# A change to a kernel

A Trainium2 kernel in raw Bass. Each change is traced through the code before it is run; then its result is given, and at the end why.

## The inputs

From the reference program:

~~~python
D_MODEL = 1024
BATCH = 1
SEQ = 512
DEPTH = 2
GRID_W = 64
CTX_LEN = 256
N_MOD = 9
FFN_DIM = 256 * ((8 * D_MODEL // 3 + 255) // 256)
SSD_P = 64
SSD_HEADS = D_MODEL // SSD_P
SSD_DI = SSD_HEADS * SSD_P
SSD_G = 2
SSD_N = 128
D_CONV = 5
CONV_CH = SSD_DI + 2 * SSD_G * SSD_N
CHUNK = 128
MLA_DN = 128
MLA_DR = 64
MLA_DV = 128
MLA_HEADS = D_MODEL // MLA_DV
MLA_Q_RANK = 3 * D_MODEL // 8
MLA_KV_RANK = D_MODEL // 4
GQA_HD = 64
GQA_HQ = D_MODEL // GQA_HD
GQA_HKV = GQA_HQ // 4
GQA_REP = GQA_HQ // GQA_HKV
WINDOW = 128
QBLK = 128
ROPE_BASE = 10000.0
EPS = 1e-6
N_EVEN = (DEPTH + 1) // 2
N_ODD = DEPTH // 2
_E0 = SSD_DI
_E1 = _E0 + CONV_CH
_E2 = _E1 + 2 * SSD_HEADS
_E3 = _E2 + MLA_Q_RANK
_E4 = _E3 + MLA_KV_RANK
E_SPLITS = [_E0, _E1, _E2, _E3, _E4]
E_IN = _E4 + MLA_DR
MIX_E = SSD_DI + MLA_HEADS * MLA_DV
O_SPLITS = [GQA_HQ * GQA_HD, GQA_HQ * GQA_HD + GQA_HKV * GQA_HD]
O_IN = GQA_HQ * GQA_HD + 2 * GQA_HKV * GQA_HD
F32 = jnp.float32
~~~

The reference program's inputs, by name, type and shape:

~~~text
x: float32 [1, 512, 1024]
c: float32 [1, 1024]
ctx: float32 [1, 256, 1024]
c_ctx: float32 [1024]
w_mod: float32 [2, 1024, 9216]
b_mod: float32 [2, 9216]
w_ff1_in: float32 [2, 1024, 5632]
w_ff1_out: float32 [2, 2816, 1024]
w_ff2_in: float32 [2, 1024, 5632]
w_ff2_out: float32 [2, 2816, 1024]
w_in_e: float32 [1, 1024, 3296]
conv_w: float32 [1, 5, 1536]
conv_b: float32 [1, 1536]
dt_bias: float32 [1, 2, 16]
a_log: float32 [1, 2, 16]
d_skip: float32 [1, 16]
ssd_norm: float32 [1, 1024]
mla_qa_norm: float32 [1, 384]
w_qb: float32 [1, 384, 1536]
mla_kv_norm: float32 [1, 256]
w_kvb: float32 [1, 256, 2048]
mla_qn_norm: float32 [1, 128]
mla_qr_norm: float32 [1, 64]
mla_kn_norm: float32 [1, 128]
mla_kr_norm: float32 [1, 64]
w_out_e: float32 [1, 2048, 1024]
w_in_o: float32 [1, 1024, 1536]
gqa_q_norm: float32 [1, 64]
gqa_k_norm: float32 [1, 64]
sink: float32 [1, 16]
w_out_o: float32 [1, 1024, 1024]
~~~

## The kernel

This version passes the check below. Parts that the changes do not touch are left out, as marked.

~~~python
from contextlib import ExitStack
import numpy as np
import concourse.bass as bass
from concourse import mybir
F32 = mybir.dt.float32
F32R = mybir.dt.float32r
ACT = mybir.ActivationFunctionType
ALU = mybir.AluOpType
AX = mybir.AxisListType.X
P = 128
D = 1024
DB = D // P
SEQ, CTX = 512, 256
T = SEQ + CTX
# ... lines 15 to 19 left out
NT = T // P
# ... lines 21 to 23 left out
MH, DN, DR, DV = 8, 128, 64, 128
QH, KVH, HD = 16, 4, 64
PART = (8, 8, 6)
RING = 4
SLOT = 8 * P
C_ID, C_ONE, C_BLK, C_UF, C_UB, C_TF, C_TB, C_MP, C_MN, C_SW, C_COS, C_SIN = (
# ... lines 30 to 33 left out
VB_MOD, VB_SSD, VB_QA, VB_KV, VB_QN, VB_KN, VB_QR, VB_KR, VB_GQ, VB_GK, VB_CB, VB_N = (
# ... lines 35 to 65 left out
def head_norm_items():
    items = []
    for i in range(3):
        items.append(dict(kind="qa", i=i, start=i == 0, stop=i == 2, rope=False, t=T))
    for i in range(2):
        items.append(dict(kind="ckv", i=i, start=i == 0, stop=i == 1, rope=False, t=T))
    items.append(dict(kind="kr", i=0, start=True, stop=True, rope=True, t=T))
    for kind, n, rope in (("qn", MH, False), ("kn", MH, False), ("qr", MH // 2, True)):
        for i in range(n):
            items.append(dict(kind=kind, i=i, start=True, stop=True, rope=rope, t=T))
    n_even = len(items)
    for i in range(2):
        items.append(dict(kind="gk", i=i, start=True, stop=True, rope=True, t=T))
    for i in range(8):
        items.append(dict(kind="gq", i=i, start=True, stop=True, rope=True, t=SEQ))
    norms = ropes = 0
    for it in items:
# ... lines 83 to 87 left out
def build(nc, a, out):
    items, n_even = head_norm_items()
    norms_to = lambda m: sum(x["stop"] for x in items[:m])
    ropes_to = lambda m: sum(x["rope"] for x in items[:m])
    with ExitStack() as ctx:
        def sb(name, cols):
            return ctx.enter_context(nc.sbuf_tensor(name, [P, cols], F32))
        def sem(name):
            return ctx.enter_context(nc.semaphore(name))
        ps = ctx.enter_context(nc.psum_tensor("ps", [P, 4096], F32))
# ... lines 98 to 109 left out
        def bank(b, c0=0, c1=512):
            return ps[:, 512 * b + c0:512 * b + c1]
        h_sb = sb("h_sb", DB * T)
        arena = -(-nc.sbuf_base // 32) * 32
        def at(name, first, cols, dt=F32):
            return nc.alloc_sbuf_tensor_at(name, [P, cols], dt, offset=arena + 4 * first)
# ... lines 116 to 133 left out
        kn, vt = at("kn", 0, 8 * T), at("vt", 8 * T, NT * D)
        qn, qr, kr = at("qn", 16 * T, 8 * T), at("qr", 32 * T, 4 * T), at("kr", 37 * T, T)
        kr1, rope_t = at("kr1", 36 * T, T), at("rope_t", H0 + 6 * T, SEQ)
        o_hi, o_lo = at("o_hi", 16 * T, 8 * T, F32R), at("o_lo", 24 * T, 8 * T, F32R)
        xs, z, bc = at("xs", 16 * T, 8 * T), at("z", 24 * T, 8 * T), at("bc", 32 * T, 4 * T)
        PADC = T + 8
        pad, cv = at("pad", 36 * T, 2 * PADC), at("cv", 36 * T + 2 * PADC, 2 * PADC)
        dtw = at("dtw", 36 * T + 4 * PADC, 5 * T)
        btok, ee, gg = at("btok", 8 * T, NT * 256), at("ee", 10 * T, 3072), at("gg", 14 * T, 1536)
        st, xdt = at("st", 36 * T, 5120), at("xdt", 36 * T + 5120, 2048)
# ... lines 144 to 150 stand in the diff
        ring = sb("ring", RING * SLOT)
        cst = sb("cst", C_ALL)
        va, vb, vc = sb("va", VA_N), sb("vb", VB_N), sb("vc", VC_N)
        mod = sb("mod", 6 * 48)
        sc, ct = sb("sc", 16), sb("ct", 16)
        small = sb("small", 64)
# ... lines 157 to 162 stand in the diff
        u_hi, u_lo, hid_hi, hid_lo, hid_f, sqn = (blocks_(x) for x in (u_hi, u_lo, hid_hi, hid_lo, hid_f, sqn))
        sqh, rsh, prob, probT = (blocks_(x) for x in (sqh, rsh, prob, probT))
# ... lines 165 to 170 stand in the diff
        acc, rsn, kr, kr1 = acc[:, :], rsn[:, :], kr[:, :], kr1[:, :]
        def c_(at, n=P):
            return cst[:, at:at + n]
        ident, ones, blk64 = c_(C_ID), c_(C_ONE), c_(C_BLK)
        eps = small[:, 0:1]
        dtb, alog, aexp = small[0:32, 1:2], small[0:32, 2:3], small[0:32, 3:4]
        xin = u_sb[:, :].rearrange("p (n d) -> p n d", d=D)
# ... lines 178 to 180 left out
        gv, btok = (x[:, :].rearrange("p (n d) -> p n d", d=256) for x in (gv, btok))
# ... lines 182 to 193 left out
        const_in, x_in, rows_in = sem("const_in"), sem("x_in"), sem("rows_in")
        w_full = [sem(f"w_full{i}") for i in range(RING)]
        w_used = sem("w_used")
        eps_set = sem("eps_set")
        vec_t, vec_done, sc_done = sem("vec_t"), sem("vec_done"), sem("sc_done")
        xt_done, h_loaded = sem("xt_done"), sem("h_loaded")
        c_in = sem("c_in")
        m_full = [sem("m_full0"), sem("m_full1")]
        m_came = [sem(f"m_came{i}") for i in range(8)]
        m_used, m_mm, mod_raw, mod_done = sem("m_used"), sem("m_mm"), sem("mod_raw"), sem("mod_done")
        n_sq, n_ss, n_ln, n_rs, n_t, n_u = (sem("n_" + s) for s in ("sq", "ss", "ln", "rs", "t", "u"))
        n_lo, n_ac = sem("n_lo"), sem("n_ac")
        u_kept, u_back, kr_two = sem("u_kept"), sem("u_back"), sem("kr_two")
        hn_hi, hn_lo, at_oh, y_rnd, y_low = sem("hn_hi"), sem("hn_lo"), sem("at_oh"), sem("y_rnd"), sem("y_low")
        w_split_hi, w_split_lo = sem("w_split_hi"), sem("w_split_lo")
        f_silu, f_prod, f_hi, f_lo = sem("f_silu"), sem("f_prod"), sem("f_hi"), sem("f_lo")
        o_res = sem("o_res")
# ... lines 211 to 218 stand in the diff
        a_exp = sem("a_exp")
        tk_dt, tk_dtc, tk_x, tk_xc, tk_b, tk_bc = (sem("tk_" + s) for s in ("dt", "dtc", "x", "xc", "b", "bc"))
        dc_mm, dc_exp, dc_w = sem("dc_mm"), sem("dc_exp"), sem("dc_w")
        s_xw, s_mm, s_dec, s_st = sem("s_xw"), sem("s_mm"), sem("s_dec"), sem("s_st")
        g_mm, g_done = sem("g_mm"), sem("g_done")
        y_xdt, y_r, y_seg, y_exp, y_m, y_mm, y_out = (sem("y_" + s) for s in ("xdt", "r", "seg", "exp", "m", "mm", "out"))
        m_z, m_sq, m_ss, m_ln, m_rs, m_y = (sem("m_" + s) for s in ("z", "sq", "ss", "ln", "rs", "y"))
        out_t, out_c, out_st = sem("out_t"), sem("out_c"), sem("out_st")
# ... lines 227 to 232 left out
        w_ino, w_outo = rk(a["w_in_o"][0]), rk(a["w_out_o"][0])
        def slot(s, k, m=P):
            return ring[:, s * SLOT:s * SLOT + k * m].rearrange("p (k m) -> p k m", m=m)
# ... lines 236 to 253 left out
        def block(w, k0, k, c0, m=P):
            return lambda s: [(slot(s, k, m), w[:, k0:k0 + k, bass.ds(c0, m)])]
        OUT = [(w_oute, 8, 8, T, 1, (o_hi, o_lo)), (w_oute, 0, 8, T, 1, (y_hi, y_lo)), (w_outo, 0, 8, SEQ, 4, (go_hi, go_lo))]
# ... lines 257 to 283 left out
        def sync_out(f, r):
            w, k0, nk = OUT[r][:3]
# ... lines 286 to 294 left out
        for name, count in [(x, 0) for x in ff_names(0)] + [
                ("even", n_even), ("v_e", 2), (("out", R_MLA), 0), ("proj", 21), (("out", R_SSD), 0)] + [
                (x, 0) for x in ff_names(1) + ff_names(2)] + [
                ("odd", len(items) - n_even), ("v_o", 2), (("out", R_GQA), 0)] + [(x, 0) for x in ff_names(3)]:
            BASE[name] = n_
            if name[0] == "ffi":
                count = 2 * PART[name[2]]
            if name[0] == "out":
# ... lines 303 to 309 stand in the diff
            transfers += here
            n_ += count
        LANDED = []
        for i in range(n_):
            LANDED.append(transfers[i] + (LANDED[i - RING] if i >= RING else 0))
        FH = {(i_f, part): FB * i_f + sum(PART[:part]) for i_f in range(4) for part in PARTS}
# ... lines 316 to 320 left out
        for i, it in enumerate(items):
# ... lines 322 to 335 left out
        def dve_split(dve, n, i=0):
# ... lines 337 to 340 left out
            dve.tensor_tensor(w_lo[:, b:b + WIDE[n]], ring[:, s:s + WIDE[n]], w_hi[:, b:b + WIDE[n]],
                              ALU.subtract).then_inc(w_split_lo, 1)
        def three_products(pe, p, n, k, hi, lo, t, start, stop, whole=False):
# ... lines 344 to 367 left out
        def act_square(act, n, d):
# ... lines 369 to 373 left out
            else:
                first = 6 * (n - 1)
                if d < 2:
                    act.wait_ge(n_ss, 7 + n)
                    if first:
                        act.wait_ge(n_ac, first)
                else:
                    act.wait_ge(n_ac, first + max(1, d - 2))
            act.activation(sqn[:, d % 2, :t], h[:, d, :t], ACT.Square).then_inc(n_sq, 1)
        def pool_squares(pool, n):
            t = NORM_T[n]
            for d in range(1, DB - 1):
# ... lines 386 to 388 left out
                pool.tensor_tensor(acc[:, :t], sqn[:, 0, :t] if d == 1 else acc[:, :t], sqn[:, d % 2, :t],
                                   ALU.add).then_inc(n_ac, 1)
        def act_norm(act, n):
# ... lines 392 to 399 left out
            act.activation(rsn[:, :t], pair(3, t), ACT.Ln, bias=eps, scale=1.0 / D).then_inc(n_ln, 1)
            act.wait_ge(n_ln, n + 1)
            act.activation(rsn[:, :t], rsn[:, :t], ACT.Exp, scale=-0.5).then_inc(n_rs, 1)
            for d in range(DB):
                act_shift(act, n, NORM_RUN[n], d)
        def act_shift(act, n, run, d):
            t = NORM_T[n]
            act.wait_ge(n_t, 8 * run + d + 1)
            for t0, t1, s in SEGS:
                if t0 < t:
                    x = act.activation(u_hi[:, d, t0:t1], hid_f[:, d % 2, t0:t1], ACT.Identity,
                                       bias=mod_group(n)[:, 0, d, s:s + 1])
# ... lines 412 to 495 left out
        def m_add(dve, w, k, slot_):
            for s in range(2):
                at_, by = m_sum[:, D * (2 * slot_ + s):D * (2 * slot_ + s) + D], sc[:, 2 * k + s:2 * k + s + 1]
# ... lines 499 to 519 left out
        def pe_mod(pe, x, slot_, used, first=4):
            pe.wait_ge(m_used, used)
            q = x[1]
            for d in range(DB):
                for s in range(2):
                    c0 = 16 * q + 2 * d + s
# ... lines 526 to 528 left out
        def dve_mod(dve, x, slot_, first=4):
# ... lines 530 to 629 left out
        def dve_ffi(dve, i_f, part):
            pieces = PIECES.get((i_f, part))
            t, n, b = FF_T[i_f], BASE["ffi", i_f, part], FH[i_f, part]
            rounds = PART[part]
# ... lines 634 to 641 left out
            def body(i):
                for jj in range(2):
# ... lines 644 to 657 left out
                    if not isinstance(j, int) or j >= 0:
                        dve.wait_ge(f_hi, i * 2 + (b + jj))
                        d = (lambda x: x[:, j:j + 1, :t] if isinstance(j, int) else x[:, bass.ds(j, 1), :t])
                        dve.tensor_tensor(d(hid_lo), hid_f[:, q:q + 1, :t], d(hid_hi), ALU.subtract).then_inc(f_lo, 1)
# ... lines 662 to 669 left out
        def act_out(act, r):
            w, k0, nk, t, g, src = OUT[r]
# ... lines 672 to 680 left out
        def dve_out_ff(dve, r):
# ... lines 682 to 684 left out
            for x in range(DB if last else DB + 2):
                if x < DB:
                    dve_split(dve, b + x)
                if x == 0:
                    dve.wait_ge(w_used, b)
                    dve.wait_ge(f_silu, FH[i_f, part] + nk)
                    dve_prod(dve, q, t).then_inc(f_prod, 1)
                if x == 1:
                    dve.wait_ge(f_hi, FH[i_f, part] + nk)
                    dve.tensor_tensor(hid_lo[:, nk - 1, :t], hid_f[:, q, :t], hid_hi[:, nk - 1, :t],
                                      ALU.subtract).then_inc(f_lo, 1)
# ... lines 696 to 705 left out
        def pe_out(pe, r):
            w, k0, nk, t, g, src = OUT[r]
            ff = r >= 3
            if ff:
                pe.wait_ge(f_lo, FH[src] + nk - 1)
            mods = MODS.get(src, []) if ff and r not in NORM_BY else []
            hi, lo = (hid_hi, hid_lo) if ff else src
            for d in range(DB):
# ... lines 714 to 717 left out
                for k in range(nk):
                    if ff and d == 0 and k == nk - 1:
                        pe.wait_ge(f_lo, FH[src] + nk)
# ... lines 721 to 726 left out
        def dve_residual(dve, r, d):
# ... lines 728 to 730 left out
            for t0, t1, s in SEGS if whole else ((0, HALF, 0), (HALF, SEQ, 0), (SEQ, T, 1)):
                if t0 < t:
                    x = dve.scalar_tensor_tensor(out=h[:, d, t0:t1],
                                                 in0=pair(d % 2)[:, t0:t1] if whole else ps_at(d % 2, t0, t1),
                                                 scalar=mod_group(g)[:, 2, d, s:s + 1],
                                                 in1=h[:, d, t0:t1], op0=ALU.mult, op1=ALU.add)
            x.then_inc(o_res, 1)
        def dve_out(dve, r):
            b = BASE["out", r]
            for d in range(DB):
                if d + 2 < DB:
                    dve_split(dve, b + d + 2)
                dve_residual(dve, r, d)
        GAIN = {"qn": VB_QN, "kn": VB_KN, "qr": VB_QR, "kr": VB_KR, "gq": VB_GQ, "gk": VB_GK}
# ... lines 745 to 750 stand in the diff
            return vb[:, k:k + 1]
        def item_chunk(it):
            kind, i = it["kind"], it["i"]
            if kind == "qa":
                return block(w_ine, 0, 8, QA0 + P * i)
            if kind == "ckv":
                return block(w_ine, 0, 8, CKV0 + P * i)
            if kind == "kr":
                return lambda s: [(slot(s, 8)[:, :, 64 * e:64 * e + 64], w_ine[:, :, KR0:KR0 + DR]) for e in range(2)]
            if kind == "qn":
                return block(w_qb, 0, 3, i * (DN + DR))
            if kind == "kn":
                return block(w_kvb, 0, 2, i * (DN + DV))
            if kind == "gk":
                return block(w_ino, 0, 8, QH * HD + P * i)
            if kind == "qr":
# ... lines 767 to 775 stand in the diff
        def sync_items(f, m0, m1):
            for m in range(m0, m1):
                f.put(item_chunk(items[m]))
        def pe_items(pe, m0, m1, norm_n):
            base = BASE["even" if m0 == 0 else "odd"]
            for q in range(m0, m1 + 2):
                if q < m1:
                    it = items[q]
                    nk, hi, lo = item_in(it)
                    if q == m0:
# ... lines 786 to 797 left out
                    elif q > m0 + 1:
                        pe.wait_ge(hn_raw, q - 1)
                        if it["kind"] in ("qn", "qr", "kn"):
                            pe.wait_ge(hn_lo, 2 if it["kind"] == "kn" else 1)
                        pe.wait_ge(w_split_lo, base + q - m0 + 1)
# ... lines 803 to 807 left out
                if m0 <= m < m1:
# ... lines 809 to 812 left out
                    if it["start"] and it["norm"] > 0:
                        pe.wait_ge(hn_ln, it["norm"])
                    w = blk64 if WIDTH[it["kind"]] == 64 else ones
                    for c0 in range(0, it["t"], 512):
                        c1 = min(it["t"], c0 + 512)
# ... lines 818 to 820 left out
                if m0 <= m < m1 and items[m]["rope"]:
                    it = items[m]
                    pe.wait_ge(hn_n, it["norm"] + 1)
                    if it["nrope"] > 0:
                        pe.wait_ge(hn_sin, it["nrope"])
                    pe.matmul(bank(6), c_(C_SW), dst_of(it)[:, 0:SEQ], start=True, stop=True).then_inc(hn_rp, 1)
        def act_items(act, m0, m1, base):
            act.preload_act_table_set(LN_EXP)
            for q in range(m0, m1 + 1):
                if q < m1:
                    it = items[q]
                    t = it["t"]
                    act.wait_ge(w_used, base + q - m0 + 1)
# ... lines 834 to 841 left out
                    act.activation(dst, src, ACT.Identity, scale=gain_of(it)).then_inc(hn_raw, 1)
                m = q - 1
                if m0 <= m and items[m]["stop"]:
# ... lines 845 to 847 left out
                    if nn >= 2:
                        act.wait_ge(hn_n, nn - 1)
                    act.activation(rsh[:, nn % 2, :t], pair(2, t), ACT.Ln, bias=eps,
                                   scale=1.0 / WIDTH[it["kind"]]).then_inc(hn_ln, 1)
                    act.wait_ge(hn_ln, nn + 1)
                    act.activation(rsh[:, nn % 2, :t], rsh[:, nn % 2, :t], ACT.Exp, scale=-0.5).then_inc(hn_rs, 1)
                    if it["kind"] in ("qa", "ckv"):
                        act.wait_ge(hn_n, nn + 1)
                        x, hi = (qa, qa_hi) if it["kind"] == "qa" else (ckv, ckv_hi)
# ... lines 857 to 868 left out
        def dve_head_norm(dve, m):
            it = items[m]
            t, nn, kind = it["t"], it["norm"], it["kind"]
# ... lines 872 to 876 left out
            x.then_inc(hn_n, 1)
            if kind in ("qa", "ckv"):
                dve.wait_ge(hn_hi, nn + 1)
                full, hi, lo = (qa, qa_hi, qa_lo) if kind == "qa" else (ckv, ckv_hi, ckv_lo)
# ... lines 881 to 883 left out
        def dve_rope(dve, it):
            nr = it["nrope"]
            d, tmp = dst_of(it)[:, 0:SEQ], rope_t[:, :]
            dve.wait_ge(hn_rp, nr + 1)
            if nr:
                dve.wait_ge(hn_fin, nr)
            dve.tensor_tensor(tmp, cst[:, C_SIN:C_SIN + SEQ], bank(6), ALU.mult).then_inc(hn_sin, 1)
            dve.tensor_tensor(d, d, cst[:, C_COS:C_COS + SEQ], ALU.mult).then_inc(hn_cos, 1)
            dve.wait_ge(hn_sin, nr + 1)
            dve.wait_ge(hn_cos, nr + 1)
            x = dve.tensor_tensor(d, d, tmp, ALU.add)
            x.then_inc(hn_fin, 1)
            if it["kind"] == "kr":
                dve.memset(kr1[0:64, :], 0.0).then_inc(kr_two, 1)
                dve.wait_ge(hn_fin, nr + 1)
                dve.tensor_copy(kr1[64:128, :], kr[64:128, :]).then_inc(kr_two, 1)
                dve.wait_ge(kr_two, 2)
                dve.memset(kr[64:128, :], 0.0).then_inc(kr_two, 1)
# ... lines 902 to 914 left out
        def pe_v_e(pe):
            for half in range(2):
                n = BASE["v_e"] + half
                pe.wait_ge(w_split_lo, n + 1)
                for i in range(NT):
# ... lines 920 to 922 left out
                    elif q == 0:
                        pe.wait_ge(hn_raw, n_even)
# ... lines 925 to 927 left out
                    mm.then_inc(w_used if i == NT - 1 else v_mm, 1)
        def pe_v_o(pe):
            pe.wait_ge(hn_raw, len(items))
            pe.wait_ge(hn_ln, norms_to(len(items)))
# ... lines 932 to 943 left out
        def dve_v_e(dve):
            dve.wait_ge(u_kept, 32 * DB)
            for half in range(2):
                for i in range(NT):
# ... lines 948 to 951 left out
                    dve.tensor_copy(vt[:, i, 512 * half:512 * half + 512], bank((half * NT + i) % 4)).then_inc(v_done, 1)
                dve_split(dve, BASE["out", R_MLA] + half)
        def dve_v_o(dve):
            for i in range(NT):
# ... lines 956 to 959 left out
                dve.tensor_copy(gv[:, i, :], bank(i, 0, 256)).then_inc(v_done, 1)
        units = []
        for hh in range(MH):
            e = 64 * (hh % 2)
            for qt in range(NT):
                q0 = P * qt
                keys = [(0, SEQ), (SEQ, T)] if qt < 4 else [(SEQ, T)]
                sco = []
                at = 0
                for part in range(2):
                    for k0, k1 in keys:
                        lhs, rhs = ((qn[:, hh, q0:q0 + P], kn[:, hh, k0:k1]),
                                    (qr[:, hh // 2, q0:q0 + P], (kr, kr1)[hh % 2][:, k0:k1]))[part]
# ... lines 973 to 1010 stand in the diff
                    x = units[q]
                    if q - u0 >= 2:
                        pe.wait_ge(at_ex, q - 1)
                    for lhs, rhs, c0, start, stop in x["sc"]:
                        mm = pe.matmul(pair(q % 2, 1024)[:, c0:c0 + rhs.shape[-1]], lhs, rhs, start=start, stop=stop)
                    mm.then_inc(at_sc, 1)
                i = q - 2
                if u0 <= i < u1:
                    pe.wait_ge(at_pn, i + 1)
                    if i > u0:
                        pe.wait_ge(at_pt, i)
                    nb = units[i]["n"] // P
                    for k in range(nb):
                        mm = pe.transpose(pair(2)[:, P * k:P * k + P], prob[:, i % 3, P * k:P * k + P], ident)
                    mm.then_inc(at_tr, 1)
                i = q - 3
                if u0 <= i < u1:
                    x = units[i]
                    pe.wait_ge(at_pt, i + 1)
                    if i - u0 >= 2:
                        pe.wait_ge(at_o, i - 1)
                    for k, v in enumerate(x["v"]):
                        mm = pe.matmul(bank(6 + i % 2)[x["o"]:x["o"] + x["m"], 0:P], v, probT[:, i % 2, P * k:P * k + P],
                                       start=k == 0, stop=k == len(x["v"]) - 1)
                    mm.then_inc(at_pv, 1)
        def act_attend(act, u0, u1):
            for q in range(u0, u1 + 3):
                if q < u1:
                    x = units[q]
                    act.wait_ge(at_nm, q + 1)
                    if q >= 3:
                        act.wait_ge(at_tr, q - 2)
# ... lines 1043 to 1051 stand in the diff
                    act.wait_ge(at_pv, i + 1)
                    act.copy(x["out"][0], bank(6 + i % 2)[x["o"]:x["o"] + x["m"], 0:P]).then_inc(at_oh, 1)
                i = q - 2
                if u0 <= i < u1:
                    act.wait_ge(at_tr, i + 1)
                    if i >= 2:
                        act.wait_ge(at_pv, i - 1)
                    n = units[i]["n"]
                    act.copy(probT[:, i % 2, :n], pair(2, n)).then_inc(at_pt, 1)
        def dve_attend(dve, u0, u1):
            for q in range(u0, u1 + 3):
                if q < u1:
# ... lines 1064 to 1092 stand in the diff
                    dve.tensor_scalar(prob[:, i % 3, :x["n"]], prob[:, i % 3, :x["n"]], ri, None,
                                      ALU.mult).then_inc(at_pn, 1)
                i = q - 3
                if u0 <= i < u1:
                    x = units[i]
# ... lines 1098 to 1103 stand in the diff
            for i in range(12):
                f.put(block(w_ine, 0, 8, XBC0 + P * i))
            for i in range(8):
                f.put(block(w_ine, 0, 8, Z0 + P * i))
        def pe_proj(pe):
            pe.wait_ge(o_res, RES[R_MLA] + 8)
            for q in range(len(PJ)):
# ... lines 1111 to 1119 left out
        def act_proj(act):
            b = BASE["proj"]
            for q in range(len(PJ) + 1):
                if q < len(PJ):
                    kind, i = PJ[q]
# ... lines 1125 to 1127 left out
                    if kind == "dt":
                        act.activation(dtw[:, 0, :], pair(0)[0:32, :], ACT.Identity, bias=dtb).then_inc(pj_ev, 1)
                    elif kind == "c":
# ... lines 1131 to 1134 left out
                        act.copy(pad[:, i % 2, 2:2 + SEQ], pair(q % 4)[:, 0:SEQ]).then_inc(cv_pad, 1)
                        act.copy(pad[:, i % 2, 4 + SEQ:4 + T], pair(q % 4)[:, SEQ:T]).then_inc(pj_ev, 1)
                    else:
                        act.activation(two(z[:, i, :]), halves(q % 4), ACT.Silu).then_inc(pj_ev, 1)
                if q >= 2 and PJ[q - 1][0] == "c":
# ... lines 1140 to 1142 left out
                    bias = vb[:, VB_CB + i:VB_CB + i + 1]
                    act.activation(dst[:, 0:SEQ], cv[:, i % 2, 0:SEQ], ACT.Silu, bias=bias)
                    act.activation(dst[:, SEQ:T], cv[:, i % 2, 2 + SEQ:2 + T], ACT.Silu, bias=bias).then_inc(cv_out, 1)
# ... lines 1146 to 1149 left out
            act.activation(dtw[:, 1, :], dtw[:, 1, :], ACT.Exp, scale=-1.0).then_inc(dt_exp, 1)
            act.wait_ge(dt_exp, 1)
            act.activation(dtw[:, 2, :], dtw[:, 1, :], ACT.Ln, bias=1.0).then_inc(dt_ln, 1)
            act.activation(aexp, alog, ACT.Exp).then_inc(a_exp, 1)
        def dve_proj(dve):
            dve.wait_ge(at_o, n_mla)
# ... lines 1156 to 1164 left out
            for i in range(len(PJ) - 2):
# ... lines 1166 to 1173 left out
                for tap in range(5):
                    w = vc[:, 12 * tap + i:12 * tap + i + 1]
                    if tap:
                        dve.wait_ge(cv_tap, 5 * i + tap)
                        dve.scalar_tensor_tensor(out=y, in0=pad[:, i % 2, tap:tap + n], scalar=w, in1=y,
                                                 op0=ALU.mult, op1=ALU.add).then_inc(cv_tap, 1)
                    else:
                        dve.tensor_scalar(y, pad[:, i % 2, 0:n], w, None, ALU.mult).then_inc(cv_tap, 1)
            dve.wait_ge(dt_ln, 1)
            dve.scalar_tensor_tensor(out=dtw[:, 3, :], in0=dtw[:, 0, :], scalar=0.0, in1=dtw[:, 2, :],
                                     op0=ALU.max, op1=ALU.add).then_inc(dt_dt, 1)
            dve.wait_ge(dt_dt, 1)
            dve.wait_ge(a_exp, 1)
            dve.tensor_scalar(dtw[:, 4, :], dtw[:, 3, :], aexp, -1.0, ALU.mult, ALU.mult).then_inc(dt_da, 1)
# ... lines 1188 to 1210 left out
        def dve_turn(dve):
            dve.wait_ge(tk_dt, 1)
            dve.tensor_copy(dtk_all, bank(0, 0, 384)).then_inc(tk_dtc, 1)
# ... lines 1214 to 1216 left out
            for c2 in range(3):
                dve.wait_ge(tk_b, c2 + 1)
                dve.tensor_copy(btok_all[:, 512 * c2:512 * c2 + 512], bank(6 + c2 % 2)).then_inc(tk_bc, 1)
            dve.wait_ge(dc_exp, 1)
            dve.tensor_tensor(wdt[:, 0], dec[:, 0:96].rearrange("p (c h) -> p c h", c=NT), dtk[:, 0, :, 0:16], ALU.mult)
            dve.tensor_tensor(wdt[:, 1], dec[:, 96:192].rearrange("p (c h) -> p c h", c=NT), dtk[:, 0, :, 16:32],
                              ALU.mult).then_inc(dc_w, 1)
# ... lines 1224 to 1319 left out
        def pe_y(pe, g):
            for v in range(12 * g, 12 * g + 13):
# ... lines 1322 to 1334 left out
                if w >= 12 * g:
# ... lines 1336 to 1342 left out
                    for pp in range(2):
                        for eo in range(2):
                            i = 2 * pp + eo
                            at = bank(6 + w % 2)[64 * eo:64 * eo + 64, P * pp:P * pp + P]
# ... lines 1347 to 1461 left out
        def _(sp):
# ... lines 1463 to 1515 left out
            sp.wait_ge(out_st, 16 * (SEQ // P))
        @block_.tensor
        def _(pe):
# ... lines 1519 to 1523 left out
            pe.wait_ge(x_in, 16 * NT)
# ... lines 1525 to 1539 left out
            pe.wait_ge(hn_fin, ropes_to(n_even))
            pe.wait_ge(kr_two, 3)
            pe.wait_ge(hn_n, norms_to(n_even))
            pe_attend(pe, 0, n_mla)
            pe.wait_ge(at_o, n_mla)
# ... lines 1545 to 1552 left out
            pe_merge(pe)
            pe_out(pe, R_SSD)
            for i_f in (1, 2):
                pe_norm(pe, FF_NORM[i_f])
                pe_ff(pe, i_f)
            pe_norm(pe, 4)
            pe_items(pe, n_even, len(items), 4)
# ... lines 1560 to 1567 stand in the diff
            for n in range(SEQ // P):
                if n >= 2:
                    pe.wait_ge(out_c, 2 * (n - 1))
                for d in range(DB):
                    if n == 0:
                        pe.wait_ge(o_res, RES[R_FF(3, 2)] + d + 1)
                    mm = pe.transpose(pair(2 + n % 2, 1024)[:, P * d:P * d + P], h[:, d, P * n:P * n + P], ident)
                mm.then_inc(out_t, 1)
        @block_.scalar
        def _(act):
# ... lines 1578 to 1581 left out
            for n, (v, rn) in enumerate(((va, VA_N), (vb, VB_N), (vc, VC_N))):
                act.copy(v[:, :], bank(7)[:, P * n:P * n + rn]).then_inc(vec_done, 1)
            for d in range(DB):
                act.wait_ge(xt_done, d + 1)
                act.copy(h[:, d, :], pair(d % 2)).then_inc(h_loaded, 1)
# ... lines 1587 to 1600 left out
            act_y(act, 1)
            act_merge(act)
            act_out(act, R_SSD)
            for i_f in (1, 2):
                act_norm(act, FF_NORM[i_f])
                act_ff(act, i_f)
            act_norm(act, 4)
# ... lines 1608 to 1614 stand in the diff
            for n in range(SEQ // P):
                act.wait_ge(out_t, n + 1)
                act.wait_ge(w_used, n_)
                act.copy(xin[:, n, 0:512], pair(2 + n % 2, 1024)[:, 0:512]).then_inc(out_c, 1)
                act.copy(xin[:, n, 512:1024], pair(2 + n % 2, 1024)[:, 512:1024]).then_inc(out_c, 1)
        @block_.vector
        def _(dve):
# ... lines 1622 to 1640 left out
            dve_merge(dve)
            dve_out(dve, R_SSD)
            for i_f in (1, 2):
                dve_norm(dve, FF_NORM[i_f])
                dve_ff(dve, i_f)
            dve_norm(dve, 4)
            dve_items(dve, n_even, len(items))
# ... lines 1648 to 1654 stand in the diff
        @block_.gpsimd
        def _(pool):
            pool_mod_first(pool)
            for part in PARTS:
                pool_mod(pool, 0, part)
            pool_squares(pool, 1)
            pool_keep(pool)
            pool_fetch(pool)
            for g in range(2):
                pool_states(pool, g)
                pool_y(pool, g)
            pool_merge(pool)
            pool_squares(pool, 2)
            for part in PARTS:
                pool_mod(pool, 1, part)
            pool_squares(pool, 3)
# ... lines 1671 to 1676 stand in the diff
          "mla_kv_norm", "w_kvb", "mla_qn_norm", "mla_qr_norm", "mla_kn_norm", "mla_kr_norm", "w_out_e",
          "w_in_o", "gqa_q_norm", "gqa_k_norm", "sink", "w_out_o"]
def kernel(**inputs):
    import concourse.bacc as bacc
    from concourse.bass_utils import run_bass_kernel_spmd
    nc = bacc.Bacc("TRN2", target_bir_lowering=False, num_devices=1)
    arrays = {"shape_constants": shape_constants()}
# ... lines 1684 to 1693 left out
~~~

## The check

Each version is built for the chip and then run in the instruction-level simulator with its race detector on. The run must end, and the outputs must be finite and agree with the reference within bounds. A version can fail by a data race, a semaphore race, a deadlock, NaN or inf, wrong values, a read of memory that it has not written, or a refusal by the build. The simulator fills memory that was never written with NaN and refuses most reads of bytes that still belong to an earlier tile. The race detector takes semaphore waits and drains, with what follows from them, as order. Queue order serves between TensorE's matmuls and transposes, except in the row-tile case below; on another engine it does not order a compute instruction's write after an earlier compute instruction's read, whatever the distance. It also counts as data races, when nothing orders them, two engines on one PSUM bank and 32-partition quadrant, reads included; two matmuls from different row tiles of one tiling mode into one bank and quadrant; and two Pool instructions in which different Q7 cores both read or both write the same 16 partitions, the cores being counted from each operand's start partition. A wait on an engine's compute instruction covers its earlier compute instructions. Most reads of SBUF or PSUM bytes last written under another tensor's name are refused, padding included.

## Change 1, to the kernel above

~~~diff
--- before.py
+++ after.py
@@ -144,7 +144,9 @@
         rr, mf = at("rr", W0, 2048), at("mf", W0 + 2048, 1024)
         dtk, dec, wdt = at("dtk", W0 + 3072, 384), at("dec", W0 + 3456, 384), at("wdt", W0 + 3840, 192)
         y_hi, y_lo = at("y_hi", 0, 8 * T, F32R), at("y_lo", 8 * T, 8 * T, F32R)
-        gq, gk, gv = at("gq", 16 * T, 8 * T), at("gk", 24 * T, 2 * T), at("gv", 26 * T, NT * 256)
+        gq, gk, gv = at("gq", 16 * T, 8 * T), at("gk", 24 * T, 4 * T), at("gv", 28 * T, NT * 256)
+        WIN = 10 * P
+        gp, gpt = at("gp", 30 * T, 3 * WIN), at("gpt", 30 * T + 3 * WIN, 2 * WIN)
         go_hi, go_lo = at("go_hi", 0, 8 * SEQ, F32R), at("go_lo", 8 * T, 8 * SEQ, F32R)
         assert H0 + 6 * T + SEQ <= W0 and 36 * T + 4 * PADC + 5 * T <= W0
         sb("stretch", (arena - nc.sbuf_base) // 4 + 51 * T)
@@ -157,6 +159,7 @@
         dskip = sb("dskip", 8)
         sink = sb("sink", QH)
         stat = sb("stat", 32)
+        gst = sb("gst", 64)
         def blocks_(x, t=T):
             return x[:, :].rearrange("p (b t) -> p b t", t=t)
         h = blocks_(h_sb)
@@ -165,6 +168,8 @@
         qa, ckv, qa_hi, qa_lo, ckv_hi, ckv_lo = (blocks_(x) for x in (qa, ckv, qa_hi, qa_lo, ckv_hi, ckv_lo))
         kn, qn, qr, o_hi, o_lo = (blocks_(x) for x in (kn, qn, qr, o_hi, o_lo))
         xs, z, bc, y_hi, y_lo, gq, gk = (blocks_(x) for x in (xs, z, bc, y_hi, y_lo, gq, gk))
+        gp, gpt = blocks_(gp, WIN), blocks_(gpt, WIN)
+        gst = gst[:, :].rearrange("p (b k e) -> p b k e", b=4, e=2)
         go_hi, go_lo = blocks_(go_hi, SEQ), blocks_(go_lo, SEQ)
         pad, cv = blocks_(pad, PADC), blocks_(cv, PADC)
         dtw = dtw[0:32, :].rearrange("p (b t) -> p b t", t=T)
@@ -211,8 +216,12 @@
         hn_sq, hn_raw, hn_ss, hn_ln, hn_rs, hn_n, hn_rp, hn_sin, hn_cos, hn_fin = (
             sem("hn_" + s) for s in ("sq", "raw", "ss", "ln", "rs", "n", "rp", "sin", "cos", "fin"))
         v_mm, v_done = sem("v_mm"), sem("v_done")
-        at_sc, at_mk, at_m0, at_m1, at_nm, at_ex, at_sk, at_l, at_ri, at_pn, at_tr, at_pt, at_pv, at_o = (
-            sem("at_" + s) for s in ("sc", "mk", "m0", "m1", "nm", "ex", "sk", "l", "ri", "pn", "tr", "pt", "pv", "o"))
+        at_sc, at_m0, at_nm, at_ex, at_ri, at_pn, at_tr, at_pt, at_pv, at_o = (
+            sem("at_" + s) for s in ("sc", "m0", "nm", "ex", "ri", "pn", "tr", "pt", "pv", "o"))
+        kk_two = sem("kk_two")
+        wn_sc, wn_mk, wn_mx, wn_m, wn_nm, wn_sk, wn_ex, wn_es, wn_l, wn_ri, wn_n0, wn_n1, wn_tr, wn_pt, wn_pv, wn_hi, wn_lo = (
+            sem("wn_" + s) for s in ("sc", "mk", "mx", "m", "nm", "sk", "ex", "es", "l", "ri", "n0", "n1", "tr", "pt", "pv",
+                                     "hi", "lo"))
         pj_ev = sem("pj_ev")
         cv_pad, cv_tap, cv_out, pad_zero = sem("cv_pad"), sem("cv_tap"), sem("cv_out"), sem("pad_zero")
         dt_abs, dt_exp, dt_ln, dt_dt, dt_da = (sem("dt_" + s) for s in ("abs", "exp", "ln", "dt", "da"))
@@ -303,7 +312,7 @@
                 count = DB
             here = [1] * count
             if name in ("even", "odd"):
-                here = [2 if it["kind"] in ("qr", "gq", "kr") else 1
+                here = [2 if it["kind"] in ("qr", "kr") else 1
                         for it in (items[:n_even] if name == "even" else items[n_even:])]
             if name == "v_e":
                 here = [2, 2]
@@ -745,6 +754,8 @@
         WIDTH = {"qa": 384, "ckv": 256, "kr": 64, "qn": 128, "kn": 128, "qr": 64, "gk": 64, "gq": 64}
         DST = {"qa": qa, "ckv": ckv, "qn": qn, "kn": kn, "qr": qr, "gk": gk, "gq": gq}
         def dst_of(it):
+            if it["kind"] == "gk":
+                return gk[:, 2 * it["i"], :]
             return kr if it["kind"] == "kr" else DST[it["kind"]][:, it["i"], :]
         def gain_of(it):
             k = {"qa": VB_QA + it["i"], "ckv": VB_KV + it["i"]}.get(it["kind"], GAIN.get(it["kind"]))
@@ -767,9 +778,7 @@
                 c0 = 2 * i * (DN + DR) + DN
                 return lambda s: [(slot(s, 3)[:, :, 64 * e:64 * e + 64],
                                    w_qb[:, :, c0 + e * (DN + DR):c0 + e * (DN + DR) + 64]) for e in range(2)]
-            c0 = HD * (8 * (i // 4) + i % 4)
-            return lambda s: [(slot(s, 8)[:, :, 64 * e:64 * e + 64],
-                               w_ino[:, :, c0 + 4 * HD * e:c0 + 4 * HD * e + 64]) for e in range(2)]
+            return block(w_ino, 0, 8, P * i)
         def item_in(it):
             return {"qn": (3, qa_hi, qa_lo), "qr": (3, qa_hi, qa_lo),
                     "kn": (2, ckv_hi, ckv_lo)}.get(it["kind"], (8, u_hi, u_lo))
@@ -973,38 +982,10 @@
                         sco.append((lhs, rhs, k0 - keys[0][0], part == 0, part == 1))
                 at = T - keys[0][0]
                 tiles = range(NT) if qt < 4 else range(4, NT)
-                units.append(dict(sc=sco, n=at, masks=[], scale=(DN + DR) ** -0.5, sink=None, m=DV, o=0,
+                units.append(dict(sc=sco, n=at, scale=(DN + DR) ** -0.5, m=DV, o=0,
                                   v=[vt[:, k, DV * hh:DV * hh + DV] for k in tiles],
                                   out=(o_hi[:, hh, q0:q0 + P], o_lo[:, hh, q0:q0 + P])))
         n_mla = len(units)
-        for hh in range(QH):
-            b, e8, ii = hh // 8, (hh % 8) // 4, hh % 4
-            e, g = 64 * e8, hh // 4
-            for qt in range(SEQ // P):
-                q0 = P * qt
-                q = gq[e:e + 64, 4 * b + ii, q0:q0 + P]
-                sco = [(q, gk[e:e + 64, b, SEQ:T], 0, True, True)]
-                tiles = [4, 5]
-                masks = []
-                lo, hi = max(0, qt - 1), min(3, qt + 1)
-                if qt > 0:
-                    masks.append((256, c_(C_MP)))
-                if qt < 3:
-                    masks.append((256 + P * (qt + 1 - lo), c_(C_MN)))
-                sco.append((q, gk[e:e + 64, b, P * lo:P * lo + 256], 256, True, True))
-                if hi - lo == 2:
-                    sco.append((q, gk[e:e + 64, b, P * hi:P * hi + P], 512, True, True))
-                tiles += list(range(lo, hi + 1))
-                units.append(dict(sc=sco, n=P * len(tiles), masks=masks, scale=HD ** -0.5,
-                                  sink=sink[:, hh:hh + 1], m=HD, o=64 * (hh % 2),
-                                  v=[gv[:, k, HD * g:HD * g + HD] for k in tiles],
-                                  out=tuple(x[64 * (hh % 2):64 * (hh % 2) + 64, hh // 2, q0:q0 + P]
-                                            for x in (go_hi, go_lo))))
-        n_mask = n_sink = 0
-        for x in units:
-            x["nmask"], x["nsink"] = n_mask, n_sink
-            n_mask += len(x["masks"])
-            n_sink += x["sink"] is not None
         def pe_attend(pe, u0, u1):
             for q in range(u0, u1 + 3):
                 if q < u1:
@@ -1043,9 +1024,6 @@
                     act.activation(prob[:, q % 3, :x["n"]], pair(q % 2, 1024)[:, :x["n"]], ACT.Exp,
                                    bias=stat[:, 4 + q % 4:5 + q % 4], scale=x["scale"],
                                    accum_out=stat[:, 8 + q % 4:9 + q % 4]).then_inc(at_ex, 1)
-                    if x["sink"] is not None:
-                        act.activation(stat[:, 12 + q % 4:13 + q % 4], x["sink"], ACT.Exp,
-                                       bias=stat[:, 4 + q % 4:5 + q % 4]).then_inc(at_sk, 1)
                 i = q - 3
                 if u0 <= i:
                     x = units[i]
@@ -1064,29 +1042,16 @@
                     x = units[q]
                     dve.wait_ge(at_sc, q + 1)
                     s = pair(q % 2, 1024)
-                    for c0, mk in x["masks"]:
-                        dve.tensor_tensor(s[:, c0:c0 + P], mk, s[:, c0:c0 + P], ALU.add).then_inc(at_mk, 1)
-                    if x["masks"]:
-                        dve.wait_ge(at_mk, x["nmask"] + len(x["masks"]))
                     m = stat[:, q % 4:q % 4 + 1]
                     dve.tensor_reduce(m, s[:, :x["n"]], AX, ALU.max).then_inc(at_m0, 1)
                     dve.wait_ge(at_m0, q + 1)
                     nm = stat[:, 4 + q % 4:5 + q % 4]
-                    if x["sink"] is not None:
-                        dve.tensor_scalar(m, m, x["scale"], x["sink"], ALU.mult, ALU.max).then_inc(at_m1, 1)
-                        dve.wait_ge(at_m1, x["nsink"] + 1)
-                        dve.tensor_scalar(nm, m, -1.0, None, ALU.mult).then_inc(at_nm, 1)
-                    else:
-                        dve.tensor_scalar(nm, m, -x["scale"], None, ALU.mult).then_inc(at_nm, 1)
+                    dve.tensor_scalar(nm, m, -x["scale"], None, ALU.mult).then_inc(at_nm, 1)
                 i = q - 1
                 if u0 <= i < u1:
                     x = units[i]
                     ls = stat[:, 8 + i % 4:9 + i % 4]
                     dve.wait_ge(at_ex, i + 1)
-                    if x["sink"] is not None:
-                        dve.wait_ge(at_sk, x["nsink"] + 1)
-                        dve.tensor_tensor(ls, ls, stat[:, 12 + i % 4:13 + i % 4], ALU.add).then_inc(at_l, 1)
-                        dve.wait_ge(at_l, x["nsink"] + 1)
                     ri = stat[:, 16 + i % 4:17 + i % 4]
                     dve.reciprocal(ri, ls).then_inc(at_ri, 1)
                     dve.wait_ge(at_ri, i + 1)
@@ -1098,6 +1063,152 @@
                     dve.wait_ge(at_oh, i + 1)
                     dve.tensor_tensor(x["out"][1], bank(6 + i % 2)[x["o"]:x["o"] + x["m"], 0:P], x["out"][0],
                                       ALU.subtract).then_inc(at_o, 1)
+        WU = []
+        for x in range(8):
+            for qt in range(SEQ // P):
+                lo, hi = max(0, qt - 1), min(3, qt + 1)
+                if hi - lo == 2:
+                    tiles = ([4, 5, qt - 1, qt + 1, qt], [qt, 4, 5, qt - 1, qt + 1])
+                    order = [(0, 4, 1), (1, 1, 2), (0, 0, 2), (1, 3, 1), (0, 2, 1), (1, 4, 1), (0, 3, 1), (1, 0, 1)]
+                    first, mask = (0, 896), (256, C_MP, 256)
+                else:
+                    tiles = ([4, 5, lo, hi], [4, 5, lo, hi])
+                    order = [(0, 0, 2), (1, 0, 2), (0, 2, 2), (1, 2, 2)]
+                    first, mask = (0, 1024), ((384, C_MN, P) if qt == 0 else (256, C_MP, P))
+                WU.append(dict(x=x, g=x // 2, q0=P * qt, tiles=tiles, order=order, first=first, mask=mask, n=P * len(tiles[0])))
+        NWU = len(WU)
+        rounds = 0
+        for x in WU:
+            x["nr"], x["r0"] = -(-2 * x["n"] // 512), rounds
+            rounds += x["nr"]
+        def win(u, c0, c1):
+            return ps[:, 1536 * (u % 2) + c0:1536 * (u % 2) + c1]
+        def pool_keys(pool):
+            for b in range(2):
+                pool.wait_ge(hn_fin, items[n_even + b]["nrope"] + 1)
+                pool.wait_ge(hn_n, items[n_even + b]["norm"] + 1)
+                for e in range(2):
+                    pool.tensor_copy(gk[64 * e:64 * e + 64, 2 * b + 1, :], gk[64:128, 2 * b, :]).then_inc(kk_two, 1)
+                pool.wait_ge(kk_two, 3 * b + 2)
+                pool.tensor_copy(gk[64:128, 2 * b, :], gk[0:64, 2 * b, :]).then_inc(kk_two, 1)
+        def pool_window(pool):
+            for u in range(NWU):
+                n = WU[u]["n"]
+                pool.wait_ge(wn_ri, u + 1)
+                pool.tensor_scalar(gp[:, u % 3, n:2 * n], gp[:, u % 3, n:2 * n], gst[:, u % 4, 6, 1:2], None,
+                                   ALU.mult).then_inc(wn_n1, 1)
+        def pe_window(pe):
+            for u in range(NWU + 3):
+                if u < NWU:
+                    x = WU[u]
+                    g, q0 = x["g"], x["q0"]
+                    if u >= 2:
+                        pe.wait_ge(wn_ex, 2 * u - 2)
+                    for e, j, m in x["order"]:
+                        c = x["first"][e] + P * j
+                        k0 = P * x["tiles"][e][j]
+                        r = slice(64 * e, 64 * e + 64)
+                        mm = pe.matmul(win(u, c, c + P * m), gq[r, x["x"], q0:q0 + P], gk[r, g, k0:k0 + P * m],
+                                       start=True, stop=True)
+                    mm.then_inc(wn_sc, 1)
+                todo = list(range(WU[u - 3]["n"] // P)) if u >= 3 else []
+                if todo:
+                    y = WU[u - 3]
+                    pe.wait_ge(wn_pt, y["r0"] + y["nr"])
+                    if u >= 4:
+                        pe.wait_ge(wn_lo, u - 3)
+                i = u - 2
+                if 0 <= i < NWU:
+                    x = WU[i]
+                    nt = 2 * x["n"] // P
+                    for r in range(x["nr"]):
+                        if r == 0:
+                            pe.wait_ge(wn_n0, i + 1)
+                        if 4 * r + 4 > nt // 2 and (r == 0 or 4 * r <= nt // 2):
+                            pe.wait_ge(wn_n1, i + 1)
+                        if x["r0"] + r:
+                            pe.wait_ge(wn_pt, x["r0"] + r)
+                        for k in range(4 * r, min(nt, 4 * r + 4)):
+                            mm = pe.transpose(bank(6)[:, P * (k % 4):P * (k % 4) + P], gp[:, i % 3, P * k:P * k + P], ident)
+                        mm.then_inc(wn_tr, 1)
+                        if r < x["nr"] - 1:
+                            pe_window_values(pe, u - 3, todo[:2])
+                            todo = todo[2:]
+                pe_window_values(pe, u - 3, todo)
+        def pe_window_values(pe, u, js):
+            for j in js:
+                y = WU[u]
+                nk = y["n"] // P
+                for e in range(2):
+                    k, c = y["tiles"][e][j], y["n"] * e + P * j
+                    mm = pe.matmul(bank(7)[64 * e:64 * e + 64, 0:P], gv[:, k, HD * y["g"]:HD * y["g"] + HD],
+                                   gpt[:, u % 2, c:c + P], start=j == 0, stop=j == nk - 1)
+                if j == nk - 1:
+                    mm.then_inc(wn_pv, 1)
+        def act_window(act):
+            for u in range(NWU + 3):
+                i = u - 2
+                if 0 <= i < NWU:
+                    x = WU[i]
+                    for r in range(x["nr"]):
+                        act.wait_ge(wn_tr, x["r0"] + r + 1)
+                        if r == 0 and i >= 2:
+                            act.wait_ge(wn_pv, i - 1)
+                        c0, c1 = 512 * r, min(2 * x["n"], 512 * r + 512)
+                        act.copy(gpt[:, i % 2, c0:c1], bank(6)[:, 0:c1 - c0]).then_inc(wn_pt, 1)
+                if u < NWU:
+                    x = WU[u]
+                    n = x["n"]
+                    act.wait_ge(wn_nm, u + 1)
+                    if u >= 3:
+                        act.wait_ge(wn_tr, WU[u - 3]["r0"] + WU[u - 3]["nr"])
+                    for e in range(2):
+                        c = x["first"][e]
+                        act.activation(gp[:, u % 3, n * e:n * e + n], win(u, c, c + n), ACT.Exp,
+                                       bias=gst[:, u % 4, 2, e:e + 1], scale=HD ** -0.5,
+                                       accum_out=gst[:, u % 4, 4, e:e + 1]).then_inc(wn_ex, 1)
+                    act.wait_ge(wn_sk, u + 1)
+                    act.activation(gst[:, u % 4, 5, :], gst[:, u % 4, 3, :], ACT.Exp).then_inc(wn_es, 1)
+                if u >= 3:
+                    y = WU[u - 3]
+                    act.wait_ge(wn_pv, u - 2)
+                    act.copy(go_hi[:, y["x"], y["q0"]:y["q0"] + P], bank(7, 0, P)).then_inc(wn_hi, 1)
+        def dve_window(dve):
+            for u in range(NWU + 3):
+                if u < NWU:
+                    x = WU[u]
+                    f = gst[:, u % 4]
+                    dve.wait_ge(wn_sc, u + 1)
+                    c0, mk, w = x["mask"]
+                    s = win(u, 0, 1536).rearrange("p (b n) -> p b n", n=512)[:, 0:3:2, c0:c0 + w]
+                    dve.tensor_tensor(s, c_(mk, w).rearrange("p (o n) -> p o n", o=1).broadcast_to([P, 2, w]), s,
+                                      ALU.add).then_inc(wn_mk, 1)
+                    dve.wait_ge(wn_mk, u + 1)
+                    c = x["first"][1]
+                    s = win(u, 0, 2 * c).rearrange("p (b n) -> p b n", n=c)[:, :, 0:x["n"]]
+                    dve.tensor_reduce(f[:, 0, :], s, AX, ALU.max).then_inc(wn_mx, 1)
+                    sk = sink[:, 2 * x["x"]:2 * x["x"] + 2]
+                    dve.wait_ge(wn_mx, u + 1)
+                    dve.scalar_tensor_tensor(out=f[:, 1, :], in0=f[:, 0, :], scalar=HD ** -0.5, in1=sk,
+                                             op0=ALU.mult, op1=ALU.max).then_inc(wn_m, 1)
+                    dve.wait_ge(wn_m, u + 1)
+                    dve.tensor_scalar(f[:, 2, :], f[:, 1, :], -1.0, None, ALU.mult).then_inc(wn_nm, 1)
+                    dve.tensor_tensor(f[:, 3, :], sk, f[:, 1, :], ALU.subtract).then_inc(wn_sk, 1)
+                i = u - 1
+                if 0 <= i < NWU:
+                    f, n = gst[:, i % 4], WU[i]["n"]
+                    dve.wait_ge(wn_ex, 2 * i + 2)
+                    dve.wait_ge(wn_es, i + 1)
+                    dve.tensor_tensor(f[:, 4, :], f[:, 4, :], f[:, 5, :], ALU.add).then_inc(wn_l, 1)
+                    dve.wait_ge(wn_l, i + 1)
+                    dve.reciprocal(f[:, 6, :], f[:, 4, :]).then_inc(wn_ri, 1)
+                    dve.wait_ge(wn_ri, i + 1)
+                    dve.tensor_scalar(gp[:, i % 3, 0:n], gp[:, i % 3, 0:n], f[:, 6, 0:1], None, ALU.mult).then_inc(wn_n0, 1)
+                if u >= 3:
+                    y = WU[u - 3]
+                    o = slice(y["q0"], y["q0"] + P)
+                    dve.wait_ge(wn_hi, u - 2)
+                    dve.tensor_tensor(go_lo[:, y["x"], o], bank(7, 0, P), go_hi[:, y["x"], o], ALU.subtract).then_inc(wn_lo, 1)
         PJ = [("dt", 0)] + [("c", i) for i in range(12)] + [("z", i) for i in range(8)]
         def sync_proj(f):
             f.put(block(w_ine, 0, 8, DT0))
@@ -1560,8 +1671,9 @@
             pe_v_o(pe)
             pe.wait_ge(v_done, 18)
             pe.wait_ge(hn_fin, ropes_to(len(items)))
-            pe_attend(pe, n_mla, len(units))
-            pe.wait_ge(at_o, len(units))
+            pe.wait_ge(kk_two, 6)
+            pe_window(pe)
+            pe.wait_ge(wn_lo, NWU)
             pe_out(pe, R_GQA)
             pe_norm(pe, 5)
             pe_ff(pe, 3)
@@ -1608,7 +1720,7 @@
             act_items(act, n_even, len(items), BASE["odd"])
             for c in range(2):
                 act_split(act, BASE["out", R_GQA] + c)
-            act_attend(act, n_mla, len(units))
+            act_window(act)
             act_out(act, R_GQA)
             act_norm(act, 5)
             act_ff(act, 3)
@@ -1648,7 +1760,7 @@
             for c in range(2):
                 dve_split(dve, BASE["out", R_GQA] + c)
             dve_v_o(dve)
-            dve_attend(dve, n_mla, len(units))
+            dve_window(dve)
             dve_out(dve, R_GQA)
             dve_norm(dve, 5)
             dve_ff(dve, 3)
@@ -1671,6 +1783,8 @@
             for part in (0, 2):
                 pool_mod(pool, 2, part)
             pool_squares(pool, 4)
+            pool_keys(pool)
+            pool_window(pool)
             pool_squares(pool, 5)
 INPUTS = ["x", "c", "ctx", "c_ctx", "w_mod", "b_mod", "w_ff1_in", "w_ff1_out", "w_ff2_in", "w_ff2_out",
           "w_in_e", "conv_w", "conv_b", "dt_bias", "a_log", "d_skip", "ssd_norm", "mla_qa_norm", "w_qb",
~~~

### Trace

1. The hunks, in order.
- Arena: `gk` grows to 4T columns (24T to 28T). `gv` moves to 28T (1536 columns, to 30T). `gp` starts at 30T (3840 columns, to 35T) and `gpt` at 35T (2560 columns).
- `gst`, 64 new columns, viewed as [4, 8, 2].
- Semaphores: several `at_` ones go; `kk_two` and the `wn_` family arrive.
- `here`: "gq" becomes one transfer.
- `dst_of`: "gk" goes to block 2i. The gq chunk becomes the plain block `P * i`.
- The GQA units, with masks and sinks, leave the attend functions.
- New: `WU`, `win`, `pool_keys`, `pool_window`, `pe_window`, `pe_window_values`, `act_window`, `dve_window`, on banks 0 to 5 (scores), 6 (transposes) and 7 (values).
- The call sites on PE, ACT, DVE and Pool follow.

2. Head order. Chunk i now holds heads 2i and 2i+1, and `item_chunk` returns one pair, which matches the count 1. For unit x, `g = x // 2`; head 2x belongs to KV head 2x // 4 = x // 2. The output goes to block x with e on partitions 64e, as the old code had it (`hh // 2`, `64 * (hh % 2)`). This closes.

3. `pool_keys`. For b = 0, the copies for e = 0 and 1 read `gk[64:128, 0]` and write block 1, rows 0:64 and 64:128; `kk_two` becomes 2. After `pool.wait_ge(kk_two, 3 * b + 2)` the third copy overwrites `gk[64:128, 0]` from rows 0:64, giving 3. For b = 1 the wait is for 5 and the end is 6, which PE awaits. Blocks g = 2b and 2b+1 then carry each key head in both halves. Counting cores from the operand starts, 64:128 is always cores 0 to 3 here, and 0:64 likewise, so the copies agree among themselves. Full-height Pool work comes later through `wn_ri`, which descends from `kk_two` 6. The preceding `pool_squares` feeds norm 4, and so `hn_fin`. No conflict.

4. Arena. Each read of `gp` and `gpt` in the window covers columns that ACT wrote under that name: exps fill 0:2n, copies fill 0:2n in 512s. Where `u_hi`, `H0` and `W0` lie is left out. The assertion gives W0 at or above about 45T, past `gpt`'s end at 38.4T, so the split weights stay clear.

5. Semaphore trip. PE at u awaits `wn_ex` 2u-2, both exps of unit u-2, before reusing that half of PSUM. ACT at u copies rounds of u-2, then awaits `wn_nm` u+1. DVE at u awaits `wn_sc` u+1, then finishes u-1 by `wn_ex` 2u, and in the tail awaits `wn_hi` u-2. PE's `wn_lo` u-3 at u >= 4 is met by DVE's iteration u-1. At u = NWU + 2 = 34, PE handles only values of unit 31, and awaits `wn_pt` for all rounds, which ACT gave at its iteration 33. No cycle appears. For nt = 10 the `wn_n1` wait falls at r = 1 (columns 512 to 1023, past n = 640's start); for nt = 8 also at r = 1 (512). Both cover the Pool half.

6. Masks and maxima. A middle unit has n = 640 and `first = (0, 896)`. The mask view picks banks 0 and 2, columns 256:512: e0 tiles 2 and 3 are qt-1 and qt+1, and 1280:1536 is e1 tiles 3 and 4, the same. With c = 896 the reduction takes 0:640 and 896:1536. For qt = 0 the mask at 384 is on tile 1, for qt = 3 at 256 on tile 2. DVE takes one PSUM input, which the Trainium skill's PSUM page allows. `gst` slots repeat every fourth unit: the exp's accumulator at u is preceded by `wn_nm` u+1, which covers the older reciprocal, and the Pool read of slot 6 is behind `wn_tr` of u-3. These close.

7. Score matmuls. `r = slice(64 * e, 64 * e + 64)` makes e = 0 and e = 1 two row tiles of a 64-row mode. Could both write one bank? For an edge unit, e0 is 0:512 (bank 0) and e1 is 1024:1536 (bank 2): apart. For a middle unit, u = 1, window banks 3 to 5: e0 tile 4 sits at 512:640 and e1 tile 0 at 896:1024, both in the window's second bank, bank 4, on all output partitions.

8. What orders that pair? `order` starts with `(0, 4, 1)` and ends with `(1, 0, 1)`, with six matmuls between. Those between go to the other two banks and alternate row tiles. No `wait_ge` stands inside the `for e, j, m` loop, and the only increment is on the last matmul. Queue order links row tile 0's matmuls to one another and row tile 1's likewise, but for the check it does not order this pair's writes, which come from different row tiles of one tiling mode and go into one bank and quadrant. The Trainium skill's PSUM page says that different row tiles cannot access one bank at the same time and that software must synchronise them, a collision ending in an error or wrong sums. The TensorE page says that matmuls start and end in program order, so the distance of six may keep them apart in time. But the check states that queue order does not serve across row tiles of one tiling mode and counts two such writes into one bank and quadrant as a race. Disjoint columns do not help, since the count is by bank and quadrant. The separation in the list is therefore distance, not order.

9. Remaining places. In `pe_window_values` the operands have 128 rows and outputs on partitions 64e: column tiles in different quadrants, so their groups in bank 7 do not clear each other. Bank 6 is guarded by `wn_pt` per round. ACT's read of bank 7 precedes DVE's through `wn_hi`, and PE returns after `wn_lo`. Across units, the reuse of a window follows `wn_ex`, which descends from `wn_sc`.

10. Weighing. Values, slots and waits are consistent throughout. The one unclosed access is bank 4 (or bank 1 for even u) of every middle unit, shared by the e0 and e1 matmuls with only queue distance between them. It is present on every schedule from u = 1. The forecast is a data race on PSUM; the residual doubt is whether the detector accepts the six matmuls between as enough.

Verdict before the run: it fails with a data race (chance of passing: 36 in 100).

### Result

The version failed with a data race.

~~~text
PsumBankConflict: PSUM bank conflict (core 0): PE WRITE(ps) and the earlier PE WRITE(ps) both use PSUM bank 4, partitions 0-31, and nothing orders them: the earlier instruction is PE instruction #14018 and engine PE is only synchronized with PE instructions through #14013. PSUM collision: two Tensor Engine matmuls from different row tiles (stationary operands at SBUF partitions 0 and 64, tiling mode 64x128) write the same PSUM bank quadrant (partitions 0-127 and 0-127) without ordering. The PE array runs different row tiles of one tiling mode concurrently; on trn2 this is NRT error 1004 (PSUM_COLLISION) at 4 or more fp32 columns per matmul and silently wrong sums at 1-2 columns.
Prior Instruction I-13982 :  PE Matmult out=[dt.float32@ps_set+2048:[[4096, 128], [1, 128]]] in=[dt.float32@gk_102_set+128:[[3072, 64], [1, 128]], dt.float32@gq_101_set+128:[[6144, 64], [1, 128]]] start_tensor_calc=True stop_tensor_calc=True tile_size=(64, 128) tile_position=(0, 0) 
Current Instruction I-13989 :  PE Matmult out=[dt.float32@ps_set+2432:[[4096, 128], [1, 128]]] in=[dt.float32@gk_102_set+196736:[[3072, 64], [1, 128]], dt.float32@gq_101_set+393344:[[6144, 64], [1, 128]]] start_tensor_calc=True stop_tensor_calc=True tile_size=(64, 128) tile_position=(64, 0)  update:S[wn_sc]++1
~~~

## Trying a fix

Steps 7 and 8 found it: `(0, 4, 1)` of unit 1 is instruction I-13982 at column 2048, `(1, 0, 1)` is I-13989 at column 2432, both in bank 4. A repair needs a semaphore edge between them; three banks cannot hold two unshared 640-column heads.

~~~diff
--- before.py
+++ after.py
@@ -219,5 +219,5 @@
         at_sc, at_m0, at_nm, at_ex, at_ri, at_pn, at_tr, at_pt, at_pv, at_o = (
             sem("at_" + s) for s in ("sc", "m0", "nm", "ex", "ri", "pn", "tr", "pt", "pv", "o"))
-        kk_two = sem("kk_two")
+        kk_two, wn_mid = sem("kk_two"), sem("wn_mid")
         wn_sc, wn_mk, wn_mx, wn_m, wn_nm, wn_sk, wn_ex, wn_es, wn_l, wn_ri, wn_n0, wn_n1, wn_tr, wn_pt, wn_pv, wn_hi, wn_lo = (
             sem("wn_" + s) for s in ("sc", "mk", "mx", "m", "nm", "sk", "ex", "es", "l", "ri", "n0", "n1", "tr", "pt", "pv",
@@ -1099,4 +1099,5 @@
                                    ALU.mult).then_inc(wn_n1, 1)
         def pe_window(pe):
+            mids = 0
             for u in range(NWU + 3):
                 if u < NWU:
@@ -1109,6 +1110,11 @@
                         k0 = P * x["tiles"][e][j]
                         r = slice(64 * e, 64 * e + 64)
+                        if c == 896:
+                            pe.wait_ge(wn_mid, mids)
                         mm = pe.matmul(win(u, c, c + P * m), gq[r, x["x"], q0:q0 + P], gk[r, g, k0:k0 + P * m],
                                        start=True, stop=True)
+                        if c == 512:
+                            mids += 1
+                            mm.then_inc(wn_mid, 1)
                     mm.then_inc(wn_sc, 1)
                 todo = list(range(WU[u - 3]["n"] // P)) if u >= 3 else []
~~~

Only middle units have a matmul at `c == 512`, the first in `order`, and one at `c == 896`, the last. The wait takes the count that the first one raised, so every middle unit is ordered and no cycle arises. Edge units keep separate banks. `wn_sc` still sits alone on the last matmul. The risks are one more semaphore and a later fault hidden by this one, since window units past unit 1 were not reached. Chance of passing: 86 in 100.

The patched version passed the check.

The pass confirms in the simulator that the missing order was this pair's, and that no later window unit hid a fault the check sees; the patched version was not run on a chip. The patch cures the fault: in every middle unit `(1, 0, 1)` waits for `(0, 4, 1)` to complete. The wait holds `(1, 0, 1)` and what stands behind it in the PE queue; the six matmuls between are issued before it. The try's words that a repair "needs a semaphore edge" are too strict: the check takes a drain as order as well.

## Why change 1 failed

The Trainium skill's PSUM page likewise leaves that synchronisation to software.

Before the change a unit's score matmuls all used one row tile (`gq[e:e + 64, ...]`), and `at_ex` guarded reuse of its PSUM pair.

Whether a chip is harmed is unclear (not run): truly overlapping writes raise 1004, but the TensorE page says matmuls start and end in program order, and six lie between.

The trace in hindsight. Steps 7 and 8 decided it, and they hold. Step 4 is false at "`gpt`'s end at 38.4T": 35T + 2560 columns with T = 768 is 29440, or 38.33T; the margin to 45T stands. Step 4 also rested on left-out lines for `u_hi`, `H0` and `W0`. The first result settles step 10's doubt: six matmuls between do not count as order for the detector. The pass of the patched version, which leaves the rest of the window code as it was, agrees with the closings of steps 2 to 6 and 9 in the simulator.

To carry over. When matmuls from different row tiles of one tiling mode write PSUM, compute the bank and the quadrants of each output. Where two row tiles touch one bank and quadrant, look for a semaphore wait or a drain that orders them, since for this check matmuls issued in between do not count as order.
